# A change to a kernel

A Trainium2 kernel in raw Bass. Each change is traced through the code before it is run; then its result is given, and at the end why.

## The inputs

From the reference program:

~~~python
D_MODEL = 1024
BATCH = 1
SEQ = 512
DEPTH = 2
N_META = 16
BLOCK = 128
PAD = BLOCK - N_META
MLA_HEADS = 8
MLA_NOPE = 64
MLA_ROPE = 32
MLA_QK = MLA_NOPE + MLA_ROPE
MLA_V = 64
Q_LORA = 384
KV_LORA = 256
ROPE_BASE = 10000.0
FOX_HEADS = 8
FOX_DIM = 64
CONV_WIDTH = 3
D_FF = 4 * D_MODEL
EPS = 1e-6
NEG = -1e30
N_EVEN = (DEPTH + 1) // 2
N_ODD = DEPTH // 2
ATTN_SPLITS = (Q_LORA, KV_LORA, MLA_ROPE, FOX_HEADS * FOX_DIM, FOX_HEADS * FOX_DIM, FOX_HEADS * FOX_DIM, FOX_HEADS)
ATTN_IN = Q_LORA + KV_LORA + MLA_ROPE + 3 * FOX_HEADS * FOX_DIM + FOX_HEADS
MIX_OUT = MLA_HEADS * MLA_V + FOX_HEADS * FOX_DIM
DEPTH_2 = 1
D_MIX = D_MODEL
GDN_HEADS = 4
GDN_DK = 128
GDN_DV = 128
GDN_CHUNK = 64
CONV_K = 4
A_LOG_MIN = 1.0
A_LOG_MAX = 8.0
DIFF_HEADS = 4
DIFF_D = 64
ROPE_THETA = 10000.0
Q_BLOCK = 128
LAMBDA_STD = 0.1
SUBLN_EPS = 1e-5
GDN_QK = GDN_HEADS * GDN_DK
GDN_V = GDN_HEADS * GDN_DV
DIFF_QK = DIFF_HEADS * 2 * DIFF_D
DIFF_V = DIFF_HEADS * 2 * DIFF_D
def setup_inputs(seed=0):
    out = dict(first_inputs(seed))
    for name, value in second_inputs(seed + 1).items():
        if name != "x":
            out[name + "_2"] = value
    return out
def setup_inputs(seed=0):
    import zlib
    import numpy as np
    out = dict(_drawn_inputs(seed))
    spreads = {}
    factors = {'g_mix': 3.453,
     'g_mlp': 3.128,
     'g_cq': 8.0,
     'g_ckv': 8.0,
     'g_q_mla': 8.0,
     'g_k_mla': 8.0,
     'g_q_fox': 8.0,
     'g_k_fox': 8.0,
     'b_forget': 64.0,
     'w_norm_2': 4.822,
     'dt_bias_2': 8.0,
     'gdn_norm_w_2': 150.584,
     'q_norm_w_2': 8.0,
     'k_norm_w_2': 8.0,
     'lambda_q1_2': 8.0,
     'lambda_k1_2': 200.0,
     'lambda_q2_2': 3.367,
     'lambda_k2_2': 3.013,
     'subln_w_2': 194.619}
    for name, (base, spread) in spreads.items():
        noise = np.random.default_rng([zlib.crc32(name.encode()), seed]).standard_normal(out[name].shape)
        drawn = base * np.exp(spread * noise) if base else spread * noise
        out[name] = __import__('jax').numpy.asarray(drawn.astype(out[name].dtype))
    for name, factor in factors.items():
        out[name] = (out[name] * factor).astype(out[name].dtype)
    return out
~~~

## The kernel

This version passes the check below. Parts that the changes do not touch are left out, as marked.

~~~python
from contextlib import ExitStack
import numpy as np
import concourse.bass as bass
import concourse.mybir as mybir
F32 = mybir.dt.float32
F32R = mybir.dt.float32r
BF16 = mybir.dt.bfloat16
ALU = mybir.AluOpType
ACT = mybir.ActivationFunctionType
AX = mybir.AxisListType.X
D = 1024
P = 128
KC = D // P
META = 16
SEQ = 512
LEN = META + SEQ
WIN = META - 4
NW = LEN - WIN
FF = 4 * D
EPS = 1e-6
NEG = -1e30
# ... lines 22 to 27 stand in the diff
for _name, _n in (("g_mix", 2 * KC), ("g_mlp", 2 * KC), ("w_norm_2", KC), ("conv_w", 3 * KC), ("conv_w_2", 4 * 12),
                  ("g_cq", 3), ("g_ckv", 2), ("gdn_norm_w_2", 1), ("subln_w_2", 1), ("g_q_mla", 1), ("g_k_mla", 1),
                  ("g_q_fox", 1), ("g_k_fox", 1), ("q_norm_w_2", 1), ("k_norm_w_2", 1)):
    _vec(_name, _n)
def shape_tables():
# ... lines 33 to 44 left out
        for base in range(first, rows, 2 * half):
# ... lines 46 to 58 left out
    same = i[:, None] // 64 == i[None, :] // 64
    t["gdn_neg"] = np.where(same & (i[:, None] <= i[None, :]), 0, NEG).astype(f)
    for b in (1, 2, 4, 8, 16, 32):
        t[f"gdn_lvl{b}"] = ((i[:, None] // (2 * b) == i[None, :] // (2 * b)) & (i[:, None] // b % 2 == 0)
# ... lines 63 to 70 stand in the diff
class Norm:
    def __init__(self, n, gain, first, chunk_final):
        self.n, self.gain, self.first, self.chunk_final = n, gain, first, chunk_final
        self.width = LEN - first
def halves(width):
    if width <= 512:
        return [(0, width, 0)]
    return [(b, width // 2, b * (width // 2)) for b in range(2)]
def in_psum(tile, width, rows=P, row0=0):
    if width <= 512:
        return tile[row0:row0 + rows, 0, 0:width]
    return tile[row0:row0 + rows, 0:2, 0:width // 2]
def like(ap, width):
    return ap if width <= 512 else ap.rearrange("p (a b) -> p a b", a=2)
class Attention:
    def __init__(self, steps):
        self.steps = steps
        self.ring = {}
        for s, step in enumerate(steps):
            if step[0] not in ("fz", "dz", "ls", "wait"):
                self.ring[s] = len(self.ring)
    def before(self, kinds, s):
# ... lines 93 to 110 stand in the diff
        return [("mq", h), ("mk", h), ("mr", h), ("mqn", h), ("mkn", h)]
    out += prep(0) + [("wait",)] * 3
    for h in range(8):
        tiles = [("tile", h, i) for i in range(5)]
        if h < 7:
            a = prep(h + 1)
            tiles = a[:2] + tiles[:1] + a[2:] + tiles[1:]
        out += tiles
    return out
def dif_steps():
    out = []
    def prep(c):
        return [(k, c, w) for w in "qk" for k in ("dz", "dr", "dn")]
    out += prep(0) + [("wait",)] * 3
    for c in range(4):
        tiles = [(k, c, i) for i in range(4) for k in ("t1", "t2")]
# ... lines 127 to 130 left out
            tiles = tiles[:-1] + [("on", c - 1)] + tiles[-1:]
# ... lines 132 to 136 left out
def program(nc, io, out):
    ctx = ExitStack()
    with ctx:
        base = (nc.sbuf_base + 63) // 64 * 64
        end = nc.sbuf_usable_end
        place = {}
        def at(name, offset, shape, dtype=F32):
            size = int(np.prod(shape[1:])) * 4
            assert base + offset + size <= end, (name, base + offset + size - end)
            place[name] = offset + size
            return nc.alloc_sbuf_tensor_at(name, shape, dtype, offset=base + offset)
        cursor = [0]
        def take(name, shape, dtype=F32):
            size = (int(np.prod(shape[1:])) * 4 + 31) // 32 * 32
            t = at(name, cursor[0], shape, dtype)
            cursor[0] += size
            return t
        h = take("h", [P, KC, LEN])
        x_off = cursor[0]
        x_hi = take("x_hi", [P, KC, LEN], F32R)
        x_lo = take("x_lo", [P, KC, LEN], F32R)
        a_off = cursor[0]
        a_hi = take("a_hi", [P, KC, NW], F32R)
        a_lo = take("a_lo", [P, KC, NW], F32R)
        raw = take("raw", [P, 2, 2304])
# ... lines 162 to 164 left out
        tab = {}
        for n in ("ident", "ones", "pair", "zeros"):
            tab[n] = take("t_" + n, [P, P])
        id_r = take("id_r", [P, P], BF16)
        tri_r = take("tri_r", [P, P], BF16)
        scale_bc = take("scale_bc", [P, LEN])
        sq = take("sq", [P, LEN])
        acc = take("acc", [P, LEN])
        tmp = take("tmp", [P, 2, LEN])
        small = take("small", [P, 64])
        t_off = cursor[0]
        mla_cos = take("mla_cos", [P, LEN])
        mla_sin = take("mla_sin", [P, LEN])
        mla_perm = take("mla_perm", [P, P])
# ... lines 179 to 187 stand in the diff
        r_end = cursor[0]
        xo = x_off
# ... lines 190 to 195 stand in the diff
        pt = at("p", x_off + 5 * LEN * 8 + 2 * 2 * LEN * 4, [P, 2, LEN])
        x_in = at("x_in", r_off, [P, 4, D])
        meta_in = at("meta_in", r_off + 4 * D * 4, [META, D])
        sel_in = at("sel_in", a_off, [P, 8 * P])
        tri_in = at("tri_in", a_off + 4096, [P, P])
        ps = ctx.enter_context(nc.psum_tensor("ps", [P, 8, 512], F32))
        pair_of_banks = [ps[:, 2 * s:2 * s + 2, :] for s in range(4)]
        STAT = 3
        def sem(name):
            return ctx.enter_context(nc.semaphore(name))
        def sems(prefix, names):
            return {n: sem(f"{prefix}_{n}") for n in names.split()}
        s_x = [sem(f"x_landed{i}") for i in range(5)]
        s_vec, s_small, s_tab = sem("vec_landed"), sem("small_landed"), sem("tables_landed")
        s_id, s_tab0 = sem("ident_landed"), sem("first_tables_landed")
        s_vz = sem("vec_cleared")
# ... lines 212 to 216 left out
        mm_done, evicted = sem("tile_done"), sem("tile_evicted")
# ... lines 218 to 225 left out
        def link(eng, which, ins):
            s = dve_step if which == "dve" else act_step
            steps_taken[which] += 1
            ins.then_inc(s, 1)
            eng.wait_ge(s, steps_taken[which])
        def col(name, i=0, rows=P, row0=0):
            c = VEC_ROWS[name][0] + i
            return vec[row0:row0 + rows, c:c + 1]
        panels, tiles = [], []
# ... lines 235 to 256 left out
        T_OUT0 = len(tiles)
# ... lines 258 to 275 left out
        T_QB = len(tiles)
# ... lines 277 to 322 left out
        def dense_tile(pe, t, hi, lo, width, dt=0, k_ready=None, order=range(KC)):
# ... lines 324 to 409 left out
        def h_loaded(eng, c):
            eng.wait_ge(hx_a if c < 4 else hx_d, 4 if c < 4 else 5)
            if c < 4:
                eng.wait_ge(hx_d, 1)
        def after_tiles(t_last8):
            return lambda eng, c: eng.wait_ge(evicted, t_last8 + c + 1)
# ... lines 416 to 418 left out
        norm3 = Norm(3, lambda c: ("g_mlp", KC + c), META, after_tiles(T_OUT1))
        norm4 = Norm(4, lambda c: ("w_norm_2", c), META, after_tiles(T_MLP1 + 16 * 3 + 8))
        fv = sems("forget", "cleared min ln pos sum hi lo")
# ... lines 422 to 427 stand in the diff
                    dense_tile(pe, t0 + i, hi, lo, width)
                if i:
                    n = i - 1
                    pe.wait_ge(evicted, t0 + n + 1)
# ... lines 432 to 438 stand in the diff
                    ins.then_inc(v_turned, 1)
        def v_count(t0):
# ... lines 441 to 454 stand in the diff
                norm_act(act, norm0, c)
            split_hi(act, 1)
# ... lines 457 to 460 left out
            for t in range(T_V + 4):
                if 1 <= t < T_V + 2:
                    split_hi(act, t + 2)
                if t == 0:
                    act.wait_ge(evicted, 1)
                    act.wait_ge(s_small, 16)
                    link(act, "act", act.activation(sq_f, tmp[0:8, 0, :], ACT.Abs, bias=small[0:8, 0:1]))
# ... lines 468 to 479 stand in the diff
            for c in range(KC):
# ... lines 481 to 485 left out
            for t in range(T_V + 4):
                dve.wait_ge(mm_done, t + 1)
                if t >= T_V + 2:
                    dve.wait_ge(v_turned, t - T_V - 1)
# ... lines 490 to 493 left out
                else:
                    dst = lat[:, 4, :] if t == 1 else z[:, t - 2, :] if t < 10 else lat[:, t - 10, :] if t < T_V else tmp[:, t % 2, :]
# ... lines 496 to 499 left out
                if t == 0:
                    dve.wait_ge(evicted, 1)
                    dve.wait_ge(s_small, 16)
                    dve.tensor_scalar(tmp[0:8, 1, :], tmp[0:8, 0, :], small[0:8, 0:1], 0.0, ALU.add, ALU.min).then_inc(fv["min"], 1)
                if t == 2:
                    dve.wait_ge(fv["ln"], 1)
                    dve.wait_ge(fv["min"], 1)
                    dve.tensor_tensor(tmp[0:8, 0, :], sq_f, tmp[0:8, 1, :], ALU.subtract).then_inc(fv["pos"], 1)
                    dve.wait_ge(fv["pos"], 1)
                    dve.memset(sq_f, 0.0).then_inc(fv["pos"], 1)
                    dve.wait_ge(fv["pos"], 2)
# ... lines 511 to 517 stand in the diff
            return (t_bank[u % 2][0:META, i * P:(i + 1) * P] if i < 4 else ps[0:META, 7, P:2 * P])
        o_bank, ox_bank = ps[:, 6, :], ps[:, 7, 0:META]
        QT = [(0, META, META)] + [(META + P * i, P, META + P * (i + 1)) for i in range(4)]
        class Phase(Attention):
            READ_BY = {"tile": ("exp", ("tile",)), "fn": ("scales", ("fn",)), "mq": ("raw", ("mq",)), "mk": ("raw_k", ("mk",)),
# ... lines 523 to 533 stand in the diff
            def total(self, what):
                kinds = {"full": tuple(self.READ_BY), "scales": ("fn", "mqn", "dn"), "normed": ("fn", "mqn", "mkn", "dn"),
                         "q_hi": ("fn", "mqn", "mkn", "dn"), "q_lo": ("fn", "mqn", "mkn", "dn"), "squares": ("fz",),
                         "max": ("tile", "t1", "t2"), "exp": ("tile", "t1", "t2"), "recip": ("tile",),
                         "probs": ("tile", "t2"), "turned": ("tile", "t2"), "pt": ("tile", "t2"),
# ... lines 539 to 543 left out
            def wait(self, eng, what, n):
                if n > 0:
                    eng.wait_ge(self.s[what], self.base[what] + n)
            def ring_slot(self, s):
                return self.slots[self.ring[s] % len(self.slots)]
            def take_slot(self, pe, s):
                r = self.ring[s]
                for s0, r0 in self.ring.items():
                    if r0 == r - len(self.slots):
                        kind = self.steps[s0][0]
                        name, kinds = self.READ_BY[kind]
                        self.wait(pe, name, self.before(kinds, s0) + 1)
            def full(self, eng, s):
                self.wait(eng, "full", self.ring[s] + 1)
# ... lines 558 to 592 left out
        def values_pe(pe, ph, hd):
            ph.wait(pe, "pt", 5 * (hd + 1))
            ph.wait(pe, "out_lo", hd)
            c, b = hd // 2 * P, hd % 2
            v = v_tok[:, :, c:c + P]
            pe.matmul(o_bank, v[0:META, 4, :], p0T[0:META, b, :], start=True, stop=False)
            for j in range(4):
                pe.matmul(o_bank[:, j * P:512], v[:, j, :], pT[:, b, j, j * P:512], start=False, stop=(j == 3))
            ins = pe.matmul(ox_bank, v[0:META, 4, :], pxT[0:META, b, :], start=True, stop=True)
            ins.then_inc(ph.s["pv"], 1)
        def exp_act(act, ph, s):
            _, hd, i = ph.steps[s]
            q0, nq, nk = QT[i]
            u = ph.before(("tile",), s)
            ph.wait(act, "max", u + 1)
            ph.wait(act, "turned", u - 1)
            dst = pt[0:nq, u % 2, 0:nk]
            act.activation(dst if nk <= 512 else like(dst, nk), scores_view(ph, s, nq, nk), ACT.Exp,
                           bias=small[0:nq, 16 + u % 2:17 + u % 2], accum_out=small[0:nq, 18 + u % 2:19 + u % 2]).then_inc(ph.s["exp"], 1)
# ... lines 612 to 627 left out
        def max_dve(dve, ph, s):
            _, hd, i = ph.steps[s]
            q0, nq, nk = QT[i]
            u = ph.before(("tile",), s)
            ph.full(dve, s)
            ph.wait(dve, "exp", u - 1)
            src = scores_view(ph, s, nq, nk)
            dve.tensor_reduce(small[0:nq, 16 + u % 2:17 + u % 2], src, AX if nk <= 512 else mybir.AxisListType.XY,
                              ALU.max, negate=True).then_inc(ph.s["max"], 1)
        def probs_dve(dve, ph, s):
            _, hd, i = ph.steps[s]
            q0, nq, nk = QT[i]
            u = ph.before(("tile",), s)
            ph.wait(dve, "exp", u + 1)
            r = small[0:nq, 20 + u % 2:21 + u % 2]
            dve.reciprocal(r, small[0:nq, 18 + u % 2:19 + u % 2]).then_inc(ph.s["recip"], 1)
            ph.wait(dve, "recip", u + 1)
            dve.tensor_scalar(pt[0:nq, u % 2, 0:nk], pt[0:nq, u % 2, 0:nk], r, None, ALU.mult).then_inc(ph.s["probs"], 1)
        def last_of(ph, hd):
            return ph.at(("tile", hd, 4))
        def walk(eng, ph, turn, extra):
            for s in range(len(ph.steps) + extra):
# ... lines 650 to 715 stand in the diff
                    ph.wait(act, "pv", hd + 1)
                    for src, hi, lo in out_parts(hd, chunk0):
                        ins = act.activation(hi, src, ACT.Copy)
                    ins.then_inc(ph.s["out_hi"], 1)
        def out_dve(dve, ph, s, chunk0):
            for hd in range(8):
                if s == last_of(ph, hd) + 4:
                    ph.wait(dve, "out_hi", hd + 1)
# ... lines 724 to 768 stand in the diff
                    for b, w, x0 in halves(LEN):
                        ins = pe.matmul(pair_of_banks[2 + n][:, b, 0:w], tab["ones"][:, :], sq3(c0 + c)[:, x0:x0 + w],
# ... lines 771 to 776 left out
            pe.wait_ge(lt["normed"], 5)
# ... lines 778 to 805 left out
                    dve.scalar_tensor_tensor(lat[:, c0 + c, :], lat[:, c0 + c, :], col(g, c), (acc, sq)[n][:, :], ALU.mult, ALU.mult).then_inc(lt["normed"], 1)
# ... lines 807 to 902 left out
                pool.tensor_tensor(t_cos[0:96, :], qg[0:96, :], mla_cos[0:96, :], ALU.mult).then_inc(mla.s["rot_b"], 1)
# ... lines 904 to 911 left out
                    dve.tensor_tensor(like(t_sin[0:96, :], LEN), in_psum(mla.ring_slot(s), LEN, 96), like(mla_sin[0:96, :], LEN), ALU.mult).then_inc(mla.s["rot_a"], 1)
# ... lines 913 to 922 left out
                        dve.tensor_tensor(qn[0:96, :], t_sin[0:96, :], t_cos[0:96, :], ALU.add).then_inc(mla.s["rot"], 1)
# ... lines 924 to 939 left out
                    dve.tensor_tensor(lo, x, hi.bitcast(F32), ALU.subtract).then_inc(mla.s["q_lo"], 1)
# ... lines 941 to 1095 left out
        rows = at("rows", off["raw"], [P, 8, SEQ])
# ... lines 1097 to 1209 left out
        gr = sems("rows", "sigmoid scan decays last turned saved")
        CH, NCH, GH = 64, SEQ // 64, 4
        row = lambda i: rows[0:4, i, :]
# ... lines 1213 to 1232 left out
        def rows_dve(dve, k):
# ... lines 1234 to 1243 left out
            elif k == 3:
                dve.wait_ge(gr["decays"], 1)
                dve.scalar_tensor_tensor(NEG_BEG, EG, -1.0, BETA, ALU.mult, ALU.mult).then_inc(gr["last"], 1)
            else:
                dve.wait_ge(gr["turned"], 1)
                dve.tensor_copy(gcol[:, :, :, :].rearrange("p a b c -> p (a b c)"), ps[:, 7, 0:64]).then_inc(gr["saved"], 1)
        def rows_pe(pe):
            pe.wait_ge(gr["last"], 1)
# ... lines 1252 to 1255 left out
            ins.then_inc(gr["turned"], 1)
        dif = Phase([ps[:, b:b + 1, :] for b in range(4)], dif_steps(), "raw rot_a rot_b rot scales_o normed_o saved l2_sq l2_inv l2_normed", mla)
# ... lines 1258 to 1264 stand in the diff
        pd = at("pd", spare, [P, 2, 2, 512])
        d_sin, d_cos = at("d_sin", x_off + 16384, [P, SEQ]), at("d_cos", x_off + 16384 + 2080, [P, SEQ])
        def dif_pe(pe):
            pe.wait_ge(evicted, T_OUT2)
            def turn(s):
                st = step_of(dif, s)
                if st[0] in ("dr", "dn"):
                    n = dif.before((st[0],), s)
                    dif.wait(pe, "raw", n + 1)
                    dif.take_slot(pe, s)
                    w, x = (dif_perm[:, :], zg) if st[0] == "dr" else (tab["pair"][:, :], tmp[:, "qk".index(st[2]), 0:SEQ])
                    pe.matmul(dif.ring_slot(s)[:, 0, :], w, x, start=True, stop=True).then_inc(dif.s["full"], 1)
# ... lines 1277 to 1404 left out
                pool.tensor_tensor(d_cos[:, :], zg, dif_cos[:, :], ALU.mult).then_inc(dif.s["rot_b"], 1)
# ... lines 1406 to 1423 left out
                    dve.tensor_tensor(d_sin[:, :], dif.ring_slot(s)[:, 0, :], dif_sin[:, :], ALU.mult).then_inc(dif.s["rot_a"], 1)
# ... lines 1425 to 1440 left out
                    dve.scalar_tensor_tensor(pc[:, u % 2, 0:nk], pd[:, u % 2, 0, 0:nk], small[:, 20:21], pd[:, u % 2, 1, 0:nk], ALU.mult, ALU.add).then_inc(dif.s["probs"], 1)
# ... lines 1442 to 1447 left out
                    dve.tensor_tensor(zc, d_sin[:, :], d_cos[:, :], ALU.add).then_inc(dif.s["rot"], 1)
# ... lines 1449 to 1454 left out
                    dve.tensor_tensor(zc, zc, (acc, sq)[n % 2][:, 0:SEQ], ALU.mult).then_inc(dif.s["normed"], 1)
# ... lines 1456 to 1474 left out
                    dve.tensor_tensor(a_lo[:, 4 + b[1], 0:SEQ], ob[:, 3, :], a_hi[:, 4 + b[1], 0:SEQ].bitcast(F32), ALU.subtract).then_inc(dif.s["out_lo"], 1)
# ... lines 1476 to 1687 left out
                dve.tensor_tensor(AT[:, h, :], B_bank(h), YY[:, h, :], ALU.mult).then_inc(gd["at"], 1)
# ... lines 1689 to 1701 left out
                    ins = dve.tensor_tensor(blk(TT, h, j), tab["ident"][:, :], blk(LB, h, j), ALU.subtract)
# ... lines 1703 to 1791 left out
        def setup_sp(sp):
            sp.dma_start(meta_in[:, :], io["meta_tokens"]).then_inc(s_x[4], 16)
            sp.dma_start(tab["ident"][:, :], io["t_ident"]).then_inc(s_id, 16)
# ... lines 1795 to 1797 left out
            sp.wait_ge(s_vz, 1)
            for src, c0 in vec_sources[VEC_ACT:]:
                name, r0, n, rows = src
                sp.dma_start(vec_rows[r0:r0 + n, c0:c0 + rows.shape[-1]], rows).then_inc(s_vec, 16)
            load_panel(sp, 1)
# ... lines 1803 to 1809 stand in the diff
            if len(a.shape) == 3:
                a = a.rearrange("a b c -> (a b) c")
# ... lines 1812 to 1822 left out
        N_VEC = sum(n for _, n in VEC_ROWS.values())
        assert N_VEC <= P
# ... lines 1825 to 1832 stand in the diff
            pool.tensor_copy(sel_r[:, :, :].rearrange("q a b -> q (a b)"), sel_in[:, :]).then_inc(tab_ok, 1)
        def setup_pe(pe):
# ... lines 1835 to 2000 left out
~~~

## The check

Each version is built for the chip and then run in the instruction-level simulator with its race detector on. The run must end, and the outputs must be finite and agree with the reference within bounds. A version can fail by a data race, a semaphore race, a deadlock, NaN or inf, wrong values, a read of memory that it has not written, or a refusal by the build. The simulator fills memory that was never written with NaN and refuses most reads of bytes that still belong to an earlier tile.

## Change 1, to the kernel above

~~~diff
--- before.py
+++ after.py
@@ -22,6 +22,7 @@
 LAM_INIT = 0.8 - 0.6
 SUBLN_EPS = 1e-5
 PANEL = 2 * P
+SHIFT_ROW = 40
 VEC_ROWS = {}
 def _vec(name, n):
     VEC_ROWS[name] = sum(k for _, k in VEC_ROWS.values()), n
@@ -63,8 +64,17 @@
                             & (i[None, :] // b % 2 == 1)).astype(f)
     sel = np.zeros((P, 8, P), f)
     for h in range(8):
-        sel[h, h], sel[32 + h, h] = 1, 1
+        sel[h::32, h] = 1
     t["sel"] = sel.reshape(P, 8 * P)
+    shift = np.zeros((P, 4 * P), f)
+    for hd in range(8):
+        r = 64 * (hd % 2) + hd
+        shift[:, hd // 2 * P + r], shift[:, hd // 2 * P + 32 + r] = 1, 1
+    t["shift"] = shift
+    own = np.ones((P, 8), f)
+    for r in (SHIFT_ROW, 64 + SHIFT_ROW):
+        own[r:r + 5, 0:5] = np.eye(5, dtype=f)
+    t["own"] = own
     t["zeros"] = np.zeros((P, P), f)
     t["zeros"][:, 0], t["zeros"][:, 1] = EPS, SUBLN_EPS
     return t
@@ -93,18 +103,13 @@
         return sum(step[0] in kinds for step in self.steps[:s])
     def at(self, step):
         return self.steps.index(step)
-def fox_steps():
-    out = []
-    def prep(c):
-        return [("fz", c, "q"), ("fz", c, "k"), ("fn", c, "q"), ("fn", c, "k")]
-    out += prep(0) + [("wait",)] * 3
-    for h in range(8):
-        tiles = [("tile", h, i) for i in range(5)]
-        if h % 2 == 0 and h < 6:
-            a = prep(h // 2 + 1)
-            tiles = a[:2] + tiles[:2] + a[2:3] + tiles[2:3] + a[3:] + tiles[3:]
-        out += tiles
-    return out
+def fox_ring():
+    out = [("fn", c, w) for c in range(2) for w in "qk"] + [("s", 0, i) for i in (3, 2, 1, 0)] + [("sm", 0), ("nt", 0)]
+    for c in range(4):
+        body = [("u", c, 0), ("s", c + 1, 3), ("u", c, 1), ("s", c + 1, 2), ("fn", c + 2, "q"), ("u", c, 2), ("s", c + 1, 1),
+                ("fn", c + 2, "k"), ("u", c, 3), ("s", c + 1, 0), ("sm", c + 1), ("ot", c - 1), ("nt", c + 1), ("pv", c)]
+        out += [x for x in body if 0 <= x[1] < 4]
+    return out + [("ot", 3)]
 def mla_steps():
     out = []
     def prep(h):
@@ -179,9 +184,12 @@
         r_off = cursor[0]
         z = take("z", [P, KC, LEN])
         lat = take("lat", [P, 6, LEN])
-        v_tok = take("v_tok", [P, 5, 512])
-        cursor[0] += 10240
+        v_tok = at("v_tok", cursor[0], [P, 5, 512])
+        v_one = take("v_one", [P, 5, 8, 65])
+        cursor[0] += 10080
         q_hi = take("q_hi", [P, 2, 2, LEN], F32R)
+        shift_cols = at("shift_cols", cursor[0] - 3 * LEN * 4, [P, 4, P])
+        own_rows = at("own_rows", cursor[0] - LEN * 4, [P, 8])
         q_lo = at("q_lo", x_off + 5 * LEN * 4 * 2, [P, 2, 2, LEN], F32R)
         k_hi = take("k_hi", [P, 2, LEN], F32R)
         k_lo = take("k_lo", [P, 2, LEN], F32R)
@@ -190,6 +198,10 @@
         pT = at("pT", xo, [P, 2, 4, 512]); xo += 16384
         p0T = at("p0T", xo, [P, 2, SEQ]); xo += 4096
         assert xo <= x_off + 5 * LEN * 8
+        prob = at("prob", x_off, [P, 2, 1360])
+        shift_rows = at("shift_rows", x_off + 10880, [P, LEN], F32R)
+        o_tok = at("o_tok", x_off + 12992, [P, 4, P])
+        o_end = at("o_end", x_off + 15040, [META, P])
         f_rows = take("f_rows", [P, LEN], F32R)
         sel_r = take("sel_r", [P, 8, P], F32R)
         pxT = take("pxT", [P, 2, META])
@@ -422,6 +434,7 @@
         v_turned, v_saved = sem("values_turned"), sem("values_saved")
         T_V = 2 + 8 + 4
         BLOCKS = [(META + P * j, P) for j in range(4)] + [(0, META)]
+        KEYS = [(P * j, P) for j in range(4)] + [(SEQ, META)]
         def values_proj_pe(pe, t0, first, hi, lo, width, blocks):
             for i in range(5):
                 if i < 4:
@@ -432,7 +445,7 @@
                     if v_count(t0) + n >= 1:
                         pe.wait_ge(v_saved, v_count(t0) + n)
                     for j, (k0, cnt) in enumerate(blocks):
-                        c0 = k0 - blocks[-1][0] if len(blocks) == 5 else k0 - META
+                        c0 = k0 if len(blocks) == 5 else k0 - META
                         src = tmp[:, (t0 + n) % 2, c0:c0 + cnt]
                         dst = ps[:, 4 + n % 2, j * P:(j + 1) * P] if cnt == P else ps[0:cnt, 6, n % 2 * P:(n % 2 + 1) * P]
                         ins = pe.transpose(dst, src, tab["ident"][:, :])
@@ -441,14 +454,17 @@
             return 0 if t0 == T_V else 4
         def values_proj_act(act, t0, i, blocks):
             act.wait_ge(v_turned, v_count(t0) + i + 1)
-            ins = act.activation(v_tok[:, 0:4, i * P:(i + 1) * P], ps[:, 4 + i % 2, :].rearrange("p (a b) -> p a b", b=P), ACT.Copy)
             if len(blocks) == 5:
-                ins = act.activation(v_tok[0:META, 4, i * P:(i + 1) * P], ps[0:META, 6, i % 2 * P:(i % 2 + 1) * P], ACT.Copy)
+                act.activation(v_one[:, 0:4, 2 * i:2 * i + 2, 0:64], ps[:, 4 + i % 2, :].rearrange("p (a h d) -> p a h d", a=4, h=2), ACT.Copy)
+                ins = act.activation(v_one[0:META, 4, 2 * i:2 * i + 2, 0:64],
+                                     ps[0:META, 6, i % 2 * P:(i % 2 + 1) * P].rearrange("p (h d) -> p h d", h=2), ACT.Copy)
+            else:
+                ins = act.activation(v_tok[:, 0:4, i * P:(i + 1) * P], ps[:, 4 + i % 2, :].rearrange("p (a b) -> p a b", b=P), ACT.Copy)
             ins.then_inc(v_saved, 1)
         def in_proj_pe(pe):
             for t in range(T_V):
                 dense_tile(pe, t, x_hi, x_lo, LEN, k_ready=x_ready(pe, norm0) if t == 0 else stat_at(pe, norm0, 5) if t == 1 else None)
-            values_proj_pe(pe, T_V, T_V, x_hi, x_lo, LEN, BLOCKS)
+            values_proj_pe(pe, T_V, T_V, x_hi, x_lo, LEN, KEYS)
         def in_proj_act(act):
             split_hi(act, 0)
             for c in range(KC):
@@ -468,12 +484,13 @@
                     link(act, "act", act.activation(sq_f, sq_f, ACT.Exp, scale=-1.0))
                     act.activation(sq_f, sq_f, ACT.Ln, bias=tab["ones"][0:8, 0:1]).then_inc(fv["ln"], 1)
                 if t > T_V:
-                    values_proj_act(act, T_V, t - T_V - 1, BLOCKS)
+                    values_proj_act(act, T_V, t - T_V - 1, KEYS)
                 if t == 4:
                     act.wait_ge(fv["sum"], 1)
-                    act.wait_ge(fv["cleared"], 1)
-                    act.activation(f_rows[0:8, :], tmp[0:8, 1, :], ACT.Copy).then_inc(fv["hi"], 1)
-            values_proj_act(act, T_V, 3, BLOCKS)
+                    act.wait_ge(fv["cleared"], 3)
+                    act.activation(f_rows[0:8, :], tmp[0:8, 1, :], ACT.Copy)
+                    act.activation(f_rows[64:72, :], tmp[0:8, 1, :], ACT.Copy).then_inc(fv["hi"], 1)
+            values_proj_act(act, T_V, 3, KEYS)
         sq_f = sq[0:8, :]
         def in_proj_dve(dve):
             split_lo(dve, 0)
@@ -511,7 +528,8 @@
                     dve.tensor_tensor_scan(tmp[0:8, 1, :], tmp[0:8, 0, :], sq_f, 0.0, ALU.add, ALU.add).then_inc(fv["sum"], 1)
                 if t == 5:
                     dve.wait_ge(fv["hi"], 1)
-                    dve.tensor_tensor(f_rows[32:40, :], tmp[0:8, 1, :], f_rows[0:8, :].bitcast(F32), ALU.subtract).then_inc(fv["lo"], 1)
+                    dve.tensor_tensor(f_rows[32:40, :], tmp[0:8, 1, :], f_rows[0:8, :].bitcast(F32), ALU.subtract)
+                    dve.tensor_tensor(f_rows[96:104, :], tmp[0:8, 1, :], f_rows[0:8, :].bitcast(F32), ALU.subtract).then_inc(fv["lo"], 1)
         s_ring = [pair_of_banks[0], pair_of_banks[1]]
         t_bank = [ps[:, 4, :], ps[:, 5, :]]
         def meta_turned(i, u):
@@ -523,11 +541,13 @@
                        "mr": ("rot_a", ("mr",)), "mqn": ("scales", ("mqn",)), "mkn": ("scales_k", ("mkn",)),
                        "dr": ("rot_a", ("dr",)), "dn": ("scales", ("dn",)), "t1": ("exp", ("t1", "t2")), "t2": ("exp", ("t1", "t2")),
                        "on": ("scales_o", ("on",)), "ln": ("l2_inv", ("ln",))}
-            def __init__(self, slots, steps, own, after=None):
+            def __init__(self, slots, steps, own, after=None, shared=()):
                 super().__init__(steps)
                 self.slots = slots
                 self.s = dict(after.s) if after else {}
                 self.base = {n: after.base[n] + after.total(n) for n in after.s} if after else {}
+                for n, signal, count in shared:
+                    self.s[n], self.base[n] = signal, count
                 for n in ("full scales normed q_hi q_lo max exp probs turned pt pv out_hi out_lo " + own).split():
                     if n not in self.s:
                         self.s[n], self.base[n] = sem("attn_" + n), 0
@@ -650,66 +670,257 @@
                 turn(s)
         def step_of(ph, s):
             return ph.steps[s] if 0 <= s < len(ph.steps) else (None,)
-        fox = Phase(s_ring, fox_steps(), "squares recip")
         q_w = {"q": ("g_q_fox", 0), "k": ("g_k_fox", 4)}
+        fx = sems("fox", "squares full scales normed q_hi q_lo max meta_max shift exp pv o_tok out_hi out_lo")
+        fox_order = fox_ring()
+        fox_slot = {x: n for n, x in enumerate(x for x in fox_order if x[0] != "pv")}
+        fox_banks = [ps[:, 2 * n:2 * n + 2, :] for n in range(3)]
+        UNIT = (0, 512, 944, 1216)
+        UNIT_COLS = ((0, 512), (0, 416), (0, 272), (112, 256))
+        def fox_count(*step):
+            kind = step[0]
+            return 1 + [x for x in fox_order if x[0] == kind].index(step)
+        def fox_full(eng, *step):
+            eng.wait_ge(fx["full"], fox_slot[step] + 1)
+        def fox_bank(*step):
+            return fox_banks[fox_slot[step] % 3]
+        def fox_take(pe, *step):
+            n = fox_slot[step] - 3
+            for old, at_slot in fox_slot.items():
+                if at_slot == n:
+                    reader = {"fn": "scales", "s": "max", "sm": "meta_max", "nt": "shift", "u": "exp", "ot": "out_lo"}[old[0]]
+                    pe.wait_ge(fx[reader], fox_count(*old))
+        def fox_rows(x):
+            return slice(64 * x, 64 * x + 64)
+        def fox_scores(pe, c, slot, c0, q0, nq, k0, nk, diag=None):
+            for n in range(4):
+                if n == 3 and diag is not None:
+                    fox_mask(pe, slot[0:nq, :, diag:diag + min(nq, nk)], id_r, tri_r)
+                for x in range(2):
+                    r = fox_rows(x)
+                    q = (q_hi[r, c % 2, 0, q0:q0 + nq], q_hi[r, c % 2, 0, q0:q0 + nq], q_lo[r, c % 2, 0, q0:q0 + nq], sel_r[r, 2 * c + x, 0:nq])[n]
+                    k = (k_hi[r, c % 2, k0:k0 + nk], k_lo[r, c % 2, k0:k0 + nk], k_hi[r, c % 2, k0:k0 + nk], f_rows[r, k0:k0 + nk])[n]
+                    ins = pe.matmul(slot[0:nq, x, c0:c0 + nk], q, k, start=(n == 0), stop=(n == 3))
+            return ins
+        def fox_turned_scores(pe, c, slot, c0, q0, nq, k0, nk, diag=None):
+            for n in range(4):
+                if n == 3 and diag is not None:
+                    fox_mask(pe, slot[0:nk, :, diag:diag + nk], tri_r, id_r)
+                for x in range(2):
+                    r = fox_rows(x)
+                    k = (k_hi[r, c % 2, k0:k0 + nk], k_lo[r, c % 2, k0:k0 + nk], k_hi[r, c % 2, k0:k0 + nk], f_rows[r, k0:k0 + nk])[n]
+                    q = (q_hi[r, c % 2, 0, q0:q0 + nq], q_hi[r, c % 2, 0, q0:q0 + nq], q_lo[r, c % 2, 0, q0:q0 + nq], shift_rows[r, q0:q0 + nq])[n]
+                    ins = pe.matmul(slot[0:nk, x, c0:c0 + nq], k, q, start=(n == 0), stop=(n == 3))
+            return ins
+        def fox_mask(pe, dst, left, right):
+            rows, _, cols = dst.shape
+            for x in range(2):
+                pe.matmul(dst[:, x, :], left[:, 0:rows], right[:, 0:cols], start=False, stop=False)
         def fox_pe(pe):
             pe.wait_ge(evicted, T_OUT0)
+            pe.wait_ge(v_saved, 4)
             pe.wait_ge(fv["lo"], 1)
+            pe.wait_ge(fv["cleared"], 4)
             pe.wait_ge(tab_ok, 1)
-            def turn(s):
-                st = step_of(fox, s)
-                if st[0] == "fn":
-                    fox.take_slot(pe, s)
-                    w = "qk".index(st[2])
-                    fox.wait(pe, "squares", fox.before(("fz",), fox.at(("fz", st[1], st[2]))) + 1)
-                    for b, c, x0 in halves(LEN):
-                        ins = pe.matmul(fox.ring_slot(s)[:, b, 0:c], tab["pair"][:, :], tmp[:, w, x0:x0 + c], start=True, stop=True)
-                    ins.then_inc(fox.s["full"], 1)
-                if st[0] == "tile":
-                    hd, i = st[1:]
-                    if i == 0:
-                        fox.wait(pe, "q_lo", 2 * (hd // 2 + 1))
-                    tile_pe(pe, fox, s, (q_hi, q_lo), (k_hi, k_lo), P, hd // 2 % 2, hd % 2, hd)
-                for hd in range(8):
-                    if s == last_of(fox, hd) + 3:
-                        values_pe(pe, fox, hd)
-                if step_of(fox, s - 2)[0] == "tile":
-                    turn_pe(pe, fox, s - 2)
-            walk(pe, fox, turn, 4)
+            for step in fox_order:
+                kind, c = step[0:2]
+                if kind == "pv":
+                    fox_values(pe, c)
+                    continue
+                fox_take(pe, *step)
+                slot = fox_bank(*step)
+                if kind == "fn":
+                    w = "qk".index(step[2])
+                    pe.wait_ge(fx["squares"], fox_count(*step))
+                    for b, n, x0 in halves(LEN):
+                        ins = pe.matmul(slot[:, b, 0:n], tab["pair"][:, :], tmp[:, w, x0:x0 + n], start=True, stop=True)
+                if kind == "s":
+                    i = step[2]
+                    if i == 3:
+                        pe.wait_ge(fx["q_lo"], 2 * (c + 1))
+                    q0 = META + P * i
+                    k0, nk = (META, 512) if i == 3 else (0, max(q0 + P, 256))
+                    ins = fox_scores(pe, c, slot, 0, q0, P, k0, nk, q0 - k0)
+                if kind == "sm":
+                    fox_scores(pe, c, slot, 0, META + 3 * P, P, 0, META)
+                    ins = fox_scores(pe, c, slot, META, 0, P, 0, META, META)
+                if kind == "nt":
+                    pe.wait_ge(fx["meta_max"], c + 1)
+                    ins = pe.transpose(slot[:, 0, 0:P], shift_cols[:, c, :], tab["ident"][:, :])
+                if kind == "u":
+                    j = step[2]
+                    if j == 0:
+                        pe.wait_ge(fx["shift"], c + 1)
+                    q0 = P * j - (112 if j == 3 else 0)
+                    ins = fox_turned_scores(pe, c, slot, 0, q0, LEN - q0 if j else 512, P * j, P, P * j - q0)
+                    if j == 1:
+                        fox_turned_scores(pe, c, slot, 400, SEQ, META, 0, P)
+                        ins = fox_turned_scores(pe, c, slot, 416, SEQ, META, SEQ, META, 416)
+                if kind == "ot":
+                    pe.wait_ge(fx["o_tok"], c + 1)
+                    for i in range(4):
+                        pe.transpose(slot[:, 0, i * P:(i + 1) * P], o_tok[:, i, :], tab["ident"][:, :])
+                    ins = pe.transpose(slot[:, 1, 0:META], o_end[:, :], tab["ident"][0:META, 0:META])
+                ins.then_inc(fx["full"], 1)
+        def fox_values(pe, c):
+            pe.wait_ge(fx["exp"], fox_count("u", c, 3))
+            if c:
+                pe.wait_ge(fx["o_tok"], c)
+            ends = (912, 896, 1200, 1344, 928)
+            for x in range(2):
+                v = v_one[:, :, 2 * c + x, :]
+                for i in range(4):
+                    for j in range(i + 1):
+                        p0 = UNIT[j] + P * (i - j)
+                        pe.matmul(ps[:, 6 + x, 80 * i:80 * i + 65], prob[:, x, p0:p0 + P], v[:, j, :], start=(j == 0), stop=(j == i))
+                for j in range(5):
+                    n = P if j < 4 else META
+                    ins = pe.matmul(ps[0:META, 6 + x, 320:385], prob[0:n, x, ends[j]:ends[j] + META], v[0:n, j, :], start=(j == 0), stop=(j == 4))
+            ins.then_inc(fx["pv"], 1)
         def fox_act(act):
-            def turn(s):
-                st = step_of(fox, s)
-                if st[0] == "fz":
-                    w = "qk".index(st[2])
-                    if st[1]:
-                        fox.full(act, fox.at(("fn", st[1] - 1, st[2])))
-                    act.activation(tmp[:, w, :], z[:, q_w[st[2]][1] + st[1], :], ACT.Square).then_inc(fox.s["squares"], 1)
-                if st[0] == "fn":
-                    fox.full(act, s)
-                    n = fox.before(("fn",), s)
-                    fox.wait(act, "normed", n - 1)
-                    r = (acc, sq)[n % 2]
-                    link(act, "act", act.activation(like(r[:, :], LEN), in_psum(fox.ring_slot(s), LEN), ACT.Ln, scale=1.0 / 64, bias=tab["zeros"][:, 0:1]))
-                    act.activation(r[:, :], r[:, :], ACT.Exp, scale=-0.5).then_inc(fox.s["scales"], 1)
-                if st[0] == "tile":
-                    exp_act(act, fox, s)
-                b = step_of(fox, s - 2)
-                if b[0] == "tile":
-                    turned_act(act, fox, s - 2)
-                if b[0] == "fn":
-                    n = fox.before(("fn",), s - 2)
-                    fox.wait(act, "normed", n + 1)
-                    c, w = b[1:]
-                    if c >= 2:
-                        fox.full(act, last_of(fox, 2 * c - 3))
-                    if w == "q":
-                        act.activation(q_hi[0:64, c % 2, 0, :], z[0:64, c, :], ACT.Copy)
-                        ins = act.activation(q_hi[64:128, c % 2, 1, :], z[64:128, c, :], ACT.Copy)
-                    else:
-                        ins = act.activation(k_hi[:, c % 2, :], z[:, 4 + c, :], ACT.Copy)
-                    ins.then_inc(fox.s["q_hi"], 1)
-                out_act(act, fox, s, 4)
-            walk(act, fox, turn, 5)
+            def squares(c, w):
+                i = "qk".index(w)
+                if c:
+                    fox_full(act, "fn", c - 1, w)
+                act.activation(tmp[:, i, :], z[:, q_w[w][1] + c, :], ACT.Square).then_inc(fx["squares"], 1)
+            def scales(c, w):
+                n = 2 * c + "qk".index(w)
+                fox_full(act, "fn", c, w)
+                if n >= 2:
+                    act.wait_ge(fx["normed"], n - 1)
+                r = (acc, sq)[n % 2]
+                link(act, "act", act.activation(like(r[:, :], LEN), in_psum(fox_bank("fn", c, w), LEN), ACT.Ln, scale=1.0 / 64, bias=tab["zeros"][:, 0:1]))
+                act.activation(r[:, :], r[:, :], ACT.Exp, scale=-0.5).then_inc(fx["scales"], 1)
+            def hi(c, w):
+                act.wait_ge(fx["normed"], 2 * c + "qk".index(w) + 1)
+                if c >= 2:
+                    fox_full(act, "u", c - 2, 3)
+                dst, src = (q_hi[:, c % 2, 0, :], z[:, c, :]) if w == "q" else (k_hi[:, c % 2, :], z[:, 4 + c, :])
+                act.activation(dst, src, ACT.Copy).then_inc(fx["q_hi"], 1)
+            def probs(c, j):
+                fox_full(act, "u", c, j)
+                if c and j == 0:
+                    act.wait_ge(fx["pv"], c)
+                t = fox_bank("u", c, j)
+                a, b = UNIT_COLS[j]
+                if j == 1:
+                    act.activation(prob[0:META, :, 928:944], t[0:META, :, 416:432], ACT.Exp)
+                act.activation(prob[:, :, UNIT[j]:UNIT[j] + b - a], t[:, :, a:b], ACT.Exp).then_inc(fx["exp"], 1)
+            def out_hi(c):
+                fox_full(act, "ot", c)
+                t = fox_bank("ot", c)
+                act.activation(a_hi[:, 4 + c, 0:SEQ - WIN], t[:, 0, WIN:SEQ], ACT.Copy)
+                act.activation(a_hi[:, 4 + c, SEQ - WIN:NW], t[:, 1, 0:META], ACT.Copy).then_inc(fx["out_hi"], 1)
+            squares(0, "q")
+            squares(0, "k")
+            scales(0, "q")
+            scales(0, "k")
+            squares(1, "q")
+            squares(1, "k")
+            hi(0, "q")
+            hi(0, "k")
+            scales(1, "q")
+            scales(1, "k")
+            hi(1, "q")
+            hi(1, "k")
+            for c in range(4):
+                probs(c, 0)
+                if c < 2:
+                    squares(c + 2, "q")
+                probs(c, 1)
+                if c < 2:
+                    squares(c + 2, "k")
+                    scales(c + 2, "q")
+                probs(c, 2)
+                if c < 2:
+                    scales(c + 2, "k")
+                probs(c, 3)
+                if c < 2:
+                    hi(c + 2, "q")
+                    hi(c + 2, "k")
+                if c:
+                    out_hi(c - 1)
+            out_hi(3)
+        def fox_dve(dve):
+            def normed(c, w):
+                n = 2 * c + "qk".index(w)
+                dve.wait_ge(fx["scales"], n + 1)
+                zc = z[:, q_w[w][1] + c, :]
+                dve.scalar_tensor_tensor(zc, zc, col(q_w[w][0]), (acc, sq)[n % 2][:, :], ALU.mult, ALU.mult).then_inc(fx["normed"], 1)
+            def lo(c, w):
+                dve.wait_ge(fx["q_hi"], 2 * c + "qk".index(w) + 1)
+                dst, src, hi = ((q_lo[:, c % 2, 0, :], z[:, c, :], q_hi[:, c % 2, 0, :]) if w == "q" else
+                                (k_lo[:, c % 2, :], z[:, 4 + c, :], k_hi[:, c % 2, :]))
+                dve.tensor_tensor(dst, src, hi.bitcast(F32), ALU.subtract).then_inc(fx["q_lo"], 1)
+            def largest(c, i):
+                fox_full(dve, "s", c, i)
+                nk = 512 if i == 3 else META + P * (i + 1)
+                dst = fox_top[:, :] if i == 3 else shift_cols[:, c, SHIFT_ROW + i::64]
+                dve.tensor_reduce(dst, fox_bank("s", c, i)[:, :, 0:nk], AX, ALU.max, negate=True).then_inc(fx["max"], 1)
+            def largest_meta(c):
+                fox_full(dve, "sm", c)
+                cols = shift_cols[:, c, :].rearrange("p (x b) -> p x b", x=2)
+                src = fox_bank("sm", c)[:, :, 0:2 * META].rearrange("p x (i k) -> p x i k", i=2)
+                link(dve, "dve", dve.tensor_reduce(cols[:, :, SHIFT_ROW + 3:SHIFT_ROW + 5], src, AX, ALU.max, negate=True))
+                dve.wait_ge(fx["max"], 4 * c + 4)
+                last = shift_cols[:, c, SHIFT_ROW + 3::64]
+                dve.tensor_tensor(last, last, fox_top[:, :], ALU.min).then_inc(fx["meta_max"], 1)
+            def shift(c):
+                fox_full(dve, "nt", c)
+                if c:
+                    fox_full(dve, "u", c - 1, 3)
+                t = fox_bank("nt", c)[:, 0, 0:P]
+                dst = shift_rows[:, META:].rearrange("p (i q) -> p i q", i=4)
+                dve.tensor_tensor(dst, t.unsqueeze(1).broadcast_to([P, 4, P]), own_rows[:, 0:4].unsqueeze(2).broadcast_to([P, 4, P]), ALU.mult)
+                dve.tensor_scalar(shift_rows[:, 0:META], t[:, 0:META], own_rows[:, 4:5], None, ALU.mult).then_inc(fx["shift"], 1)
+            def out_of(c):
+                dve.wait_ge(fx["pv"], c + 1)
+                if c:
+                    fox_full(dve, "ot", c - 1)
+                banks = ps[:, 6:8, 0:320].rearrange("p x (i d) -> p x i d", i=4)
+                r, r_end = small[:, 20:28].rearrange("p (x i) -> p x i", x=2), small[0:META, 28:30].rearrange("p (x i) -> p x i", x=2)
+                dve.reciprocal(r, banks[:, :, :, 64])
+                link(dve, "dve", dve.reciprocal(r_end, ps[0:META, 6:8, 384:385]))
+                dve.tensor_tensor(o_tok[:, :, :].rearrange("p i (x d) -> p x i d", x=2), banks[:, :, :, 0:64],
+                                  r.unsqueeze(3).broadcast_to([P, 2, 4, 64]), ALU.mult)
+                dve.tensor_tensor(o_end[:, :].rearrange("p (x d) -> p x d", x=2), ps[0:META, 6:8, 320:384],
+                                  r_end.broadcast_to([META, 2, 64]), ALU.mult).then_inc(fx["o_tok"], 1)
+            def out_lo(c):
+                dve.wait_ge(fx["out_hi"], c + 1)
+                t = fox_bank("ot", c)
+                dve.tensor_tensor(a_lo[:, 4 + c, 0:SEQ - WIN], t[:, 0, WIN:SEQ], a_hi[:, 4 + c, 0:SEQ - WIN].bitcast(F32), ALU.subtract)
+                dve.tensor_tensor(a_lo[:, 4 + c, SEQ - WIN:NW], t[:, 1, 0:META], a_hi[:, 4 + c, SEQ - WIN:NW].bitcast(F32), ALU.subtract).then_inc(fx["out_lo"], 1)
+            dve.wait_ge(mm_done, T_OUT0)
+            for c in range(2):
+                for w in "qk":
+                    normed(c, w)
+                for w in "qk":
+                    lo(c, w)
+            for i in (3, 2, 1, 0):
+                largest(0, i)
+            largest_meta(0)
+            shift(0)
+            for c in range(4):
+                if c < 3:
+                    largest(c + 1, 3)
+                    largest(c + 1, 2)
+                    if c < 2:
+                        normed(c + 2, "q")
+                    largest(c + 1, 1)
+                    if c < 2:
+                        normed(c + 2, "k")
+                    largest(c + 1, 0)
+                    largest_meta(c + 1)
+                if c < 2:
+                    lo(c + 2, "q")
+                    lo(c + 2, "k")
+                if c:
+                    out_lo(c - 1)
+                if c < 3:
+                    shift(c + 1)
+                out_of(c)
+            out_lo(3)
+        fox_top = small[:, 30:32]
         def out_act(act, ph, s, chunk0):
             for hd in range(8):
                 if s == last_of(ph, hd) + 4:
@@ -724,45 +935,17 @@
                     for src, hi, lo in out_parts(hd, chunk0):
                         ins = dve.tensor_tensor(lo, src, hi.bitcast(F32), ALU.subtract)
                     ins.then_inc(ph.s["out_lo"], 1)
-        def fox_dve(dve):
-            dve.wait_ge(mm_done, T_OUT0)
-            for x in (q_hi, q_lo):
-                for b in range(2):
-                    dve.memset(x[64:128, b, 0, :].bitcast(F32), 0.0)
-                    dve.memset(x[0:64, b, 1, :].bitcast(F32), 0.0)
-            def turn(s):
-                st = step_of(fox, s)
-                if st[0] == "tile":
-                    max_dve(dve, fox, s)
-                p = step_of(fox, s - 1)
-                if p[0] == "tile":
-                    probs_dve(dve, fox, s - 1)
-                if p[0] == "fn":
-                    n = fox.before(("fn",), s - 1)
-                    fox.wait(dve, "scales", n + 1)
-                    zc = z[:, q_w[p[2]][1] + p[1], :]
-                    dve.scalar_tensor_tensor(zc, zc, col(q_w[p[2]][0]), (acc, sq)[n % 2][:, :], ALU.mult, ALU.mult).then_inc(fox.s["normed"], 1)
-                b = step_of(fox, s - 3)
-                if b[0] == "fn":
-                    n = fox.before(("fn",), s - 3)
-                    fox.wait(dve, "q_hi", n + 1)
-                    c, w = b[1:]
-                    if w == "q":
-                        dve.tensor_tensor(q_lo[0:64, c % 2, 0, :], z[0:64, c, :], q_hi[0:64, c % 2, 0, :].bitcast(F32), ALU.subtract)
-                        ins = dve.tensor_tensor(q_lo[64:128, c % 2, 1, :], z[64:128, c, :], q_hi[64:128, c % 2, 1, :].bitcast(F32), ALU.subtract)
-                    else:
-                        ins = dve.tensor_tensor(k_lo[:, c % 2, :], z[:, 4 + c, :], k_hi[:, c % 2, :].bitcast(F32), ALU.subtract)
-                    ins.then_inc(fox.s["q_lo"], 1)
-                out_dve(dve, fox, s, 4)
-            walk(dve, fox, turn, 5)
         lt = sems("latent", "squares sums scales normed pe_gained pe_turned pe_sin pe_cos pe_ready pe_squares v v_saved")
         LAT = [("g_cq", 0, 0, 3), ("g_ckv", 3, 3, 2)]
         kg, sqk, rn_k, t_sin, t_cos, qg, rn_q = [z[:, i, :] for i in range(7)]
         ukv = raw[:, UKV_PANEL % 2, 0:2048].rearrange("q (k n) -> q k n", k=2)
         uq = raw[:, UQ_PANEL % 2, 0:2304].rearrange("q (k n) -> q k n", k=3)
-        mla = Phase(s_ring, mla_steps(), "scales_k raw raw_k rot_a rot_b rot recip", fox)
+        after_fox = [(n, fx[n], len([x for x in fox_order if x[0] in kinds])) for n, kinds in
+                     (("full", ("fn", "s", "sm", "nt", "u", "ot")), ("scales", ("fn",)), ("normed", ("fn",)), ("q_hi", ("fn",)), ("q_lo", ("fn",)),
+                      ("max", ("s",)), ("exp", ("u",)), ("pv", ("pv",)), ("out_hi", ("ot",)), ("out_lo", ("ot",)))]
+        mla = Phase(s_ring, mla_steps(), "scales_k raw raw_k rot_a rot_b rot recip", shared=after_fox)
         def latent_pe(pe):
-            fox.wait(pe, "out_lo", 8)
+            pe.wait_ge(fx["out_lo"], 4)
             for n, (_, c0, _, cnt) in enumerate(LAT):
                 for c in range(cnt):
                     pe.wait_ge(lt["squares"], c0 + c + 1)
@@ -1258,7 +1441,7 @@
         ob = at("ob", off["w_hi"], [P, 4, 512])
         pc = at("pc", off["w_lo"], [P, 2, 512])
         zg = scale_bc[:, 0:SEQ]
-        spare = place["v_tok"]
+        spare = place["v_one"]
         l2_in = pt[:, 0, 0:SEQ]
         l2_scale = at("l2_scale", off["w_lo"] + 4096, [P, 2, SEQ])
         ROWS_AT = (14, 17, 20, 23, 26, 29)
@@ -1803,7 +1986,8 @@
             sp.dma_start(small[0:8, 0:1], io["b_forget"].rearrange("a n -> n a")).then_inc(s_small, 16)
             for n in ("ones", "pair", "zeros"):
                 sp.dma_start(tab[n][:, :], io["t_" + n]).then_inc(s_tab0, 16)
-            for t, n in ((tri_in, "tri"), (sel_in, "sel"), (mla_cos, "mla_cos"), (mla_sin, "mla_sin"), (mla_perm, "mla_perm")):
+            for t, n in ((tri_in, "tri"), (sel_in, "sel"), (mla_cos, "mla_cos"), (mla_sin, "mla_sin"), (mla_perm, "mla_perm"), (own_rows, "own"),
+                         (shift_cols[:, :, :].rearrange("p a b -> p (a b)"), "shift")):
                 sp.dma_start(t[:, :], io["t_" + n]).then_inc(s_tab, 16)
         def rows_of(name):
             a = io[name]
@@ -1825,8 +2009,14 @@
         def setup_pool(pool):
             pool.memset(vec_rows, 0.0).then_inc(s_vz, 1)
             pool.memset(f_rows[:, :].bitcast(F32), 0.0).then_inc(fv["cleared"], 1)
+            pool.wait_ge(s_vz, 1)
+            for n, r in enumerate((32, 96)):
+                pool.wait_ge(fv["cleared"], n + 1)
+                pool.memset(f_rows[r:r + 32, :].bitcast(F32), 1.0).then_inc(fv["cleared"], 1)
+            pool.wait_ge(fv["cleared"], 3)
+            pool.memset(v_one[:, :, :, 64:65], 1.0).then_inc(fv["cleared"], 1)
         def setup_pool_tables(pool):
-            pool.wait_ge(s_tab, 16 * 5)
+            pool.wait_ge(s_tab, 16 * 7)
             pool.wait_ge(s_id, 16)
             pool.tensor_copy(id_r[:, :], tab["ident"][:, :])
             pool.tensor_copy(tri_r[:, :], tri_in[:, :])
~~~

### Trace

**Step 1. Hunks in order.**
- `SHIFT_ROW = 40`. The table `sel` gains rows 64+h and 96+h. New tables are `shift` [128,512] and `own` [128,8].
- `fox_steps` is replaced by `fox_ring`.
- `v_one` [P,5,8,65] overlays `v_tok`. `shift_cols` and `own_rows` lie inside `q_hi`. `prob`, `shift_rows`, `o_tok` and `o_end` lie at x_off.
- `KEYS` replaces `BLOCKS`. Values are evicted into `v_one`, and `f_rows` gains rows 64:72 and 96:104.
- `Phase` takes `shared`.
- The whole fox phase is rewritten: banks 0-5 form a ring of three pairs, banks 6 and 7 hold values, and the `fx` semaphores are new.
- `mla` takes its bases from `after_fox`, and `latent_pe` waits on `out_lo` 4.
- `spare` moves to the end of `v_one`.
- Two DMAs join `s_tab` (now 16*7). Pool gains three memsets on `cleared`.

**Step 2. Space and overlays.** `v_one` is 5·8·65·4 = 10400 bytes, and 10400 + 10080 = 20480, the old 10240 + 10240. `q_hi` is 8448 bytes. `shift_cols` sits at 2112..4160 of it, and `own_rows` at 6336..6368. Fox writes only `q_hi[:, c % 2, 0, :]`, which is 0..2112 and 4224..6336, so these are disjoint. `prob` is 10880 bytes, `shift_rows` ends at 12992, `o_tok` at 15040 and `o_end` at 15552, all below `q_lo` at 21120. `pd` takes 8192 of the 10080 bytes past `v_one`. No other user of `spare` is printed.

**Step 3. Are the new tables ordered before their first use?** DVE overwrites columns of `shift_cols`, which a DMA filled. It does so after `fox_full(dve, "s", c, i)`. PE came through `pe.wait_ge(tab_ok, 1)`, and Pool raised `tab_ok` after `s_tab, 16 * 7`. Five DMAs plus two are seven. That chain covers `own_rows` too.

**Step 4. f_rows and the ones.** Pool zeroes all rows (1), waits for 1, sets 32:64 (2), waits for 2, sets 96:128 (3), waits for 3, and sets the ones column of `v_one` (4). ACT waits for 3 before writing rows 0:8 and 64:72. DVE writes 32:40 and 96:104 after `hi`. Rows 40:45 and 104:109 stay 1. The inputs `tmp[0:8]` and `f_rows[0:8]` share a quadrant. PE waits for `cleared` 4, `v_saved` 4 and `lo`. Ordered.

**Step 5. Is the shift placed right?** For head 7, `r` = 71, so `shift` holds ones at columns 71 and 103, which pick hi and lo of row 7. Columns 40+i and 104+i receive the negated maxima, from `SHIFT_ROW + i::64`, two columns. After the transpose, `own` keeps row 40+i only in query group i, and row 44 only for meta queries. Group 3 reads keys 16..527 as 512 columns. The missing 16 keys come from `sm`, joined by `ALU.min`.

**Step 6. Does `largest_meta` read unwritten PSUM?** `sm` writes columns 16:32 on 16 rows only, but the reduction reads 128. The first `sm` is slot 8, pair 2, banks 4-5. Slot 5, `("s",0,2)`, wrote columns 0:400 there on all rows. The stale values are finite, and they land in column 44 on partitions 16 up, which are multiplied by own = 0 or not read. No NaN comes from this.

**Step 7. Units.** j=0 is queries 0..511 at prob 0. j=1 holds queries 128..527 in columns 0..399, block 0 against 512..527 at 400, and meta at 416. j=2 has 272 columns. j=3 starts at query 272, and its columns 112..255 are queries 384..527. The sizes 512+416+16+272+144 = 1360. `ends`: 512+400 = 912, 512+384 = 896, 944+256 = 1200, 1216+128 = 1344, 928. All agree. Masks: id.T@tri gives [q,k], and tri.T@id gives [k,q].

**Step 8. Accumulation groups.** The Trainium skill's PSUM page says `first_mm` clears the bits of the whole bank in the quadrants written, not the data. In `u` j=1 the three groups in a bank follow one another, each closed before the next opens. In `fox_scores` the interleaving over x is across two banks, so the two row tiles never share one. In `fox_values` each group of i closes before the next. Sound.

**Step 9. Ring and deadlock.** Slots are 10 u00, 11 s13, 12 u01, 13 s12, 14 fn2q, 15 u02, 16 s11, 17 fn2k, 18 u03, 19 s10, 20 sm1, 21 nt1. fn2q needs `squares` 5, which ACT raises after probs(0,0). DVE's normed(2,q) needs `scales` 5, raised after probs(0,1), and u01 is already issued. lo(2) needs hi(2), after u03. Then comes shift(1), which u10 needs. Middle trip: ot0 (slot 33) needs `o_tok` 1, which DVE raises in trip 0. out_lo(0) needs out_hi(0), which is ACT's last item of trip 1. Last trip: ot2, pv3, ot3 follow with no wait backwards. No cycle.

**Step 10. out_of, the first trip.** `pv` reaches 1.
`banks = ps[:, 6:8, 0:320].rearrange("p x (i d) -> p x i d", i=4)` has shape [128,2,4,80]. The reciprocal goes to `r` [128,2,4] from `banks[:, :, :, 64]` [128,2,4], which matches. `r_end` is [16,2,1] on both sides. The link covers both reciprocals, since DVE runs them in order and the later one is waited for.

Next, the product. Input 0 is `banks[:, :, :, 0:64]`, [128,2,4,64] in order x, i, d. Input 1 is `r.unsqueeze(3).broadcast_to([P, 2, 4, 64])`, the same order. The output is `o_tok[:, :, :].rearrange("p i (x d) -> p i x d", x=2)`, with `o_tok` [128,4,128], so [128,4,2,64] in order i, x, d. Do the shapes agree? They do not: 2,4,64 against 4,2,64.

**Step 11. What follows if it is accepted.** The element counts are equal, 512 per partition. Streamed in order, input run number 1 is (x=0, i=1), while output run 1 is (i=0, x=1). Head 0 of query block 1 would thus land in head 1's columns of block 0. Only runs 0 and 7 land right. `ot` then transposes `o_tok[:, i, :]` as token block i, and no later line permutes it back. `o_end`, by contrast, is [16,2,64] on all three operands.

**Step 12. Refused or wrong?** The printed kernel reshapes operands to match everywhere: `like(r[:, :], LEN)` beside `in_psum(...)`, and `dst if nk <= 512 else like(dst, nk)`. That habit suggests the builder compares shapes. The Trainium skill does not say whether it does. A flat-streaming build would give finite wrong values instead.

**Step 13. Handover to mla.** `after_fox` counts full, scales (8), max (16), exp (16) and out_lo (4) from `fox_order`. Each matches one increment per item. `turned`, `pt` and `probs` start fresh. Nothing printed disagrees.

**Step 14. Weighing.** Layout, masks, ring and ordering close. The product into `o_tok` cannot be right on any schedule. It should first be met while the instruction is built, as [128,4,2,64] against [128,2,4,64]. If no shape comparison exists, the mixed heads and blocks give values outside the bounds. The forecast is a refusal by the build, with wrong values as the alternative.

Verdict before the run: the build refuses it (chance of passing: 5 in 100).

### Result

The version passed the check. It also gave the right result on a Trainium2 chip.

## Why change 1 passed

A near version failed with a data race:

~~~text
PsumBankConflict: PSUM bank conflict (core 0): PE WRITE(ps) and the earlier PE WRITE(ps) both use PSUM bank 2, partitions 0-31, and nothing orders them: the earlier instruction is PE instruction #944 and engine PE is only synchronized with PE instructions through #931. PSUM collision: two Tensor Engine matmuls from different row tiles (stationary operands at SBUF partitions 0 and 64, tiling mode 64x128) write the same PSUM bank quadrant (partitions 0-127 and 0-127) without ordering. The PE array runs different row tiles of one tiling mode concurrently; on trn2 this is NRT error 1004 (PSUM_COLLISION) at 4 or more fp32 columns per matmul and silently wrong sums at 1-2 columns.
[cut]
~~~

From that version to this one:

~~~diff
--- before.py
+++ after.py
@@ -693,29 +693,28 @@
         def fox_rows(x):
             return slice(64 * x, 64 * x + 64)
-        def fox_scores(pe, c, slot, c0, q0, nq, k0, nk):
+        def fox_scores(pe, c, slot, c0, q0, nq, k0, nk, diag=None):
             for n in range(4):
+                if n == 3 and diag is not None:
+                    fox_mask(pe, slot[0:nq, :, diag:diag + min(nq, nk)], id_r, tri_r)
                 for x in range(2):
                     r = fox_rows(x)
                     q = (q_hi[r, c % 2, 0, q0:q0 + nq], q_hi[r, c % 2, 0, q0:q0 + nq], q_lo[r, c % 2, 0, q0:q0 + nq], sel_r[r, 2 * c + x, 0:nq])[n]
                     k = (k_hi[r, c % 2, k0:k0 + nk], k_lo[r, c % 2, k0:k0 + nk], k_hi[r, c % 2, k0:k0 + nk], f_rows[r, k0:k0 + nk])[n]
-                    pe.matmul(slot[0:nq, x, c0:c0 + nk], q, k, start=(n == 0), stop=False)
-        def fox_turned_scores(pe, c, slot, c0, q0, nq, k0, nk):
+                    ins = pe.matmul(slot[0:nq, x, c0:c0 + nk], q, k, start=(n == 0), stop=(n == 3))
+            return ins
+        def fox_turned_scores(pe, c, slot, c0, q0, nq, k0, nk, diag=None):
             for n in range(4):
+                if n == 3 and diag is not None:
+                    fox_mask(pe, slot[0:nk, :, diag:diag + nk], tri_r, id_r)
                 for x in range(2):
                     r = fox_rows(x)
                     k = (k_hi[r, c % 2, k0:k0 + nk], k_lo[r, c % 2, k0:k0 + nk], k_hi[r, c % 2, k0:k0 + nk], f_rows[r, k0:k0 + nk])[n]
                     q = (q_hi[r, c % 2, 0, q0:q0 + nq], q_hi[r, c % 2, 0, q0:q0 + nq], q_lo[r, c % 2, 0, q0:q0 + nq], shift_rows[r, q0:q0 + nq])[n]
-                    ins = pe.matmul(slot[0:nk, x, c0:c0 + nq], k, q, start=(n == 0), stop=(n == 3 and k0 + nk <= q0))
+                    ins = pe.matmul(slot[0:nk, x, c0:c0 + nq], k, q, start=(n == 0), stop=(n == 3))
             return ins
-        def fox_mask(pe, slot, c0, left, right):
-            for n in range(2):
-                for x in range(2):
-                    r = fox_rows((x + n) % 2)
-                    ins = pe.matmul(slot[:, x, c0:c0 + P], left[r, :], right[r, :], start=False, stop=(n == 1))
-            return ins
-        def fox_small_mask(pe, slot, c0, left, right):
+        def fox_mask(pe, dst, left, right):
+            rows, _, cols = dst.shape
             for x in range(2):
-                ins = pe.matmul(slot[0:META, x, c0:c0 + META], left[0:64, 0:META], right[0:64, 0:META], start=False, stop=True)
-            return ins
+                pe.matmul(dst[:, x, :], left[:, 0:rows], right[:, 0:cols], start=False, stop=False)
         def fox_pe(pe):
             pe.wait_ge(evicted, T_OUT0)
@@ -742,10 +741,8 @@
                     q0 = META + P * i
                     k0, nk = (META, 512) if i == 3 else (0, max(q0 + P, 256))
-                    fox_scores(pe, c, slot, 0, q0, P, k0, nk)
-                    ins = fox_mask(pe, slot, q0 - k0, id_r, tri_r)
+                    ins = fox_scores(pe, c, slot, 0, q0, P, k0, nk, q0 - k0)
                 if kind == "sm":
                     fox_scores(pe, c, slot, 0, META + 3 * P, P, 0, META)
-                    fox_scores(pe, c, slot, META, 0, P, 0, META)
-                    ins = fox_small_mask(pe, slot, META, id_r, tri_r)
+                    ins = fox_scores(pe, c, slot, META, 0, P, 0, META, META)
                 if kind == "nt":
                     pe.wait_ge(fx["meta_max"], c + 1)
@@ -756,10 +753,8 @@
                         pe.wait_ge(fx["shift"], c + 1)
                     q0 = P * j - (112 if j == 3 else 0)
-                    fox_turned_scores(pe, c, slot, 0, q0, LEN - q0 if j else 512, P * j, P)
-                    ins = fox_mask(pe, slot, P * j - q0, tri_r, id_r)
+                    ins = fox_turned_scores(pe, c, slot, 0, q0, LEN - q0 if j else 512, P * j, P, P * j - q0)
                     if j == 1:
                         fox_turned_scores(pe, c, slot, 400, SEQ, META, 0, P)
-                        fox_turned_scores(pe, c, slot, 416, SEQ, META, SEQ, META)
-                        ins = fox_small_mask(pe, slot, 416, tri_r, id_r)
+                        ins = fox_turned_scores(pe, c, slot, 416, SEQ, META, SEQ, META, 416)
                 if kind == "ot":
                     pe.wait_ge(fx["o_tok"], c + 1)
~~~

The near version's fault lay in how it issued the causal mask. In `fox_scores` and `fox_turned_scores`, head `x` contracts over `fox_rows(x)` and writes bank `x` of its pair, so row tiles 0 and 64 use different banks.

The near version's mask broke that pairing. `r = fox_rows((x + n) % 2)` sent both 64-row halves into each bank, and `fox_small_mask` sent rows 0:64 into the odd bank too. Its message names bank 2, stationary operands at partitions 0 and 64, and mode 64x128. The pair is likely a score matmul (or the mask's n=0 matmul) on rows 0:64, followed by the n=1 mask on rows 64:128, in slot 4, `("s", 0, 3)`.

Here `pe.matmul(dst[:, x, :], left[:, 0:rows], right[:, 0:cols], start=False, stop=False)` contracts all 128 rows, so no second 64-row tile enters the bank. The group then closes on n == 3.

The deciding rule is in the PSUM page and the message: different row tiles of one tiling mode must not write one bank quadrant unordered. Neither says what orders a full-array matmul against a 64-row one. The clean simulator run and the correct chip result support it.

The pass also shows that the build accepted the product into `o_tok`. Its values are right by the printed lines: the output is viewed as "p i (x d) -> p x i d", in the same order x, i, d as both inputs.

The trace in hindsight. Steps 10, 11, 12 and 14 went wrong. Step 12 turned a habit of the code (`like(r[:, :], LEN)`) into a builder rule: "That habit suggests the builder compares shapes." No printed line or page gave such a rule, so refusal should not have ranked first.

Step 10 misreads the printed line: it has "p i (x d) -> p x i d", so the output is [128,2,4,64], the same as both inputs. The shapes agree, so step 11's misplaced blocks do not arise, and step 14's "cannot be right on any schedule" falls too. Step 14's "give values outside the bounds" rested on the same misreading. The order x, i, d is the same on all three operands, so the pass needs neither an insensitive check nor a builder that pairs the axes otherwise.

Step 8 closed the bank question on the score matmuls alone: "the two row tiles never share one". It never visited `fox_mask`, which writes the same bank inside the open group. Its full operands `left[:, 0:rows]`, against the 64-row slices around them, were the place to look. Step 6 is false in its premise: "`sm` writes columns 16:32 on 16 rows only". The call `fox_scores(pe, c, slot, META, 0, P, 0, META, META)` passes nq = P, so columns 16:32 are written on all 128 rows and the reduction meets no stale value there. Partitions 16 up hold real scores of queries 16..127, and `own` still discards them. Step 7 calls the group at column 416 "meta", but it is keys 512..527 against queries 512..527, the last 16 positions; its column counts stand. The ring slots and the 1360 columns of `prob` recount correctly.

To carry over. When matmuls are split into 64-row tiles, list for each PSUM bank the stationary start partition of every matmul into it, masks included, and check that no two row tiles of one mode meet there unordered. Do not forecast a build refusal from a shape mismatch unless a stated rule says the builder compares shapes.
